# A change to a kernel

A Trainium2 kernel in Tile. Each change is traced through the code before it is run; then its result is given, and at the end why.

## The inputs

From the reference program:

~~~python
D_MODEL = 1024
BATCH = 1
SEQ = 2048
DEPTH = 1
HEAD_DIM = 64
FOX_HEADS = 8
SB_HEADS = 4
POOL_GROUPS = 4
POOL_WINDOWS = (2, 4, 8, 16)
POOL_GROUP_DIM = 64
FOX_W = FOX_HEADS * HEAD_DIM
SB_W = SB_HEADS * HEAD_DIM
POOL_W = POOL_GROUPS * POOL_GROUP_DIM
D_MIX = FOX_W + POOL_W + SB_W
Q_BLOCK = 128
EPS = 1e-6
NEG = -1e30
IN_SPLITS = (
    FOX_W, FOX_W, FOX_W, FOX_W,
    FOX_HEADS,
    POOL_W, POOL_W,
    SB_W, SB_W, SB_W, SB_W,
)
D_IN = sum(IN_SPLITS)
kernel_name = "hybrid_fox_pool_stickbreak_parallel_heads"
_drawn_inputs = setup_inputs
def setup_inputs(seed: int = 0) -> dict:
    key = jax.random.key(seed)
    ks = jax.random.split(key, 10)
    x = jax.random.normal(ks[0], (BATCH, SEQ, D_MODEL), jnp.float32)
    norm_g = 1.0 + 0.02 * jax.random.normal(ks[1], (DEPTH, D_MODEL), jnp.float32)
    w_in = jax.random.normal(ks[2], (DEPTH, D_MODEL, D_IN), jnp.float32) * D_MODEL ** -0.5
    b_f = jax.random.uniform(ks[3], (DEPTH, FOX_HEADS), jnp.float32, 1.0, 4.0)
    q_norm_g = 1.0 + 0.02 * jax.random.normal(ks[4], (DEPTH, HEAD_DIM), jnp.float32)
    k_norm_g = 1.0 + 0.02 * jax.random.normal(ks[5], (DEPTH, HEAD_DIM), jnp.float32)
    w_pool = jax.random.normal(ks[6], (DEPTH, POOL_GROUPS, POOL_GROUP_DIM, POOL_GROUP_DIM), jnp.float32) * POOL_GROUP_DIM ** -0.5
    pool_scale = 1.0 + 0.02 * jax.random.normal(ks[7], (DEPTH, POOL_W), jnp.float32)
    w_out = jax.random.normal(ks[8], (DEPTH, D_MIX, D_MODEL), jnp.float32) * D_MIX ** -0.5
    return {"x": x, "norm_g": norm_g, "w_in": w_in, "b_f": b_f, "q_norm_g": q_norm_g,
            "k_norm_g": k_norm_g, "w_pool": w_pool, "pool_scale": pool_scale, "w_out": w_out}
def setup_inputs(seed=0):
    import zlib
    import numpy as np
    out = dict(_drawn_inputs(seed))
    spreads = {}
    factors = {'norm_g': 5.034, 'q_norm_g': 8.0, 'k_norm_g': 8.0, 'pool_scale': 8.0}
    for name, (base, spread) in spreads.items():
        noise = np.random.default_rng([zlib.crc32(name.encode()), seed]).standard_normal(out[name].shape)
        drawn = base * np.exp(spread * noise) if base else spread * noise
        out[name] = __import__('jax').numpy.asarray(drawn.astype(out[name].dtype))
    for name, factor in factors.items():
        out[name] = (out[name] * factor).astype(out[name].dtype)
    return out
~~~

## The kernel

This version passes the check below.

~~~python
import math
from contextlib import ExitStack
import concourse.bass as bass
import concourse.tile as tile
from concourse import mybir
from concourse._compat import with_exitstack
from concourse.masks import make_identity
F32 = mybir.dt.float32
F16 = mybir.dt.float16
BF16 = mybir.dt.bfloat16
AF = mybir.ActivationFunctionType
ALU = mybir.AluOpType
AX = mybir.AxisListType
PSUM = bass.MemoryType.PSUM
DRAM = bass.MemoryType.DRAM
P = 128
KT = 8
D = 1024
HD = 64
NH = 4
EPS = 1e-6
HS = 1024.0
WS = 32768.0
QS = 4096.0
PS = 16384.0
BS = 1024.0
NEG = -2.0 ** 120
LB = 5
LEAD = 10
DEPTH = 3
TB = 5
PB = 5
FHIA = "sv"
FHIB = "v"
FLO = "gg"
SHI = "sv"
SLO = "gg"
SA = "v"
LX = 3
PAT = [9, 9, 10, 10, 11, 11, 12, 12, 13, 13, 14, 14, 15, 15, 15, 15]
XTRA = 32
LEAD0 = 8
LEADS = {}
VB = 5
GB = 1
XD = 8
HQ = "yyyyyyyy"
HF = 3
LAH = (1, 1, 1, 1, 1)
XB = 2
HPX = (0, 0, 0, 0, 0)
QB4 = "y"
QW = "y"
QPARK = "s"
QLX = "s"
QGAT = "s"
QCD = "g"
QSPR = "s"
QMIX = "y"
QOL = "s"
QOR = "s"
QOUT = "y"
PN = 4
MN = 2
ML = 1
OA = 1
IA = (1,)
IB = (0, 15)
IS = (0, 15)
IO = (0,)
M1 = 2
M2 = 1
M3 = 3
M4 = 1
HOOK = 3
X1 = 1
X0 = 2
PBK = 5
CU0 = 3
RO0 = 6
LTA = (16, 16, 20)
LTB = (16, 16, 20)
LTS = (10, 10, 10)
KB = 5
QB = 1
QNB = 1
QTB = 3
WINDOWS = (2, 4, 8, 16)
@with_exitstack
def hybrid(ctx: ExitStack, tc, xN, w_in, w_out, ng, b_f, qg, kg, w_pool, p_scale, bands, out):
    nc = tc.nc
    v, s, g, t, sy = nc.vector, nc.scalar, nc.gpsimd, nc.tensor, nc.sync
    S = xN.shape[0]
    NT = S // P
    CH = min(1024, S)
    const = ctx.enter_context(tc.tile_pool(name="const", bufs=1))
    wpl = ctx.enter_context(tc.tile_pool(name="wpl", bufs=KT))
    big = ctx.enter_context(tc.tile_pool(name="big", bufs=1))
    xp = ctx.enter_context(tc.tile_pool(name="xp", bufs=2))
    at = ctx.enter_context(tc.tile_pool(name="at", bufs=2))
    sm = ctx.enter_context(tc.tile_pool(name="sm", bufs=3))
    pj = ctx.enter_context(tc.tile_pool(name="pj", bufs=3, space=PSUM))
    ps = ctx.enter_context(tc.tile_pool(name="ps", bufs=2, space=PSUM))
    po = ctx.enter_context(tc.tile_pool(name="po", bufs=1, space=PSUM))
    def pick(pattern, k):
        return {"v": v, "g": g, "s": s}[pattern[k % len(pattern)]]
    def dq(k):
        return {"y": sy, "s": s, "g": g}[k]
    dr = ctx.enter_context(tc.tile_pool(name="dr", bufs=1, space=DRAM))
    mix = [dr.tile([P, D], F32, name=f"mix{j}", tag=f"mix{j}") for j in range(NT)]
    gat = [dr.tile([P, D], F32, name=f"gat{j}", tag=f"gat{j}") for j in range(NT)]
    xTd = [dr.tile([P, 2, KT, P], F16, name=f"xTd{j}", tag=f"xTd{j}") for j in range(NT)]
    cd = [dr.tile([8, P], F32, name=f"cd{j}", tag=f"cd{j}") for j in range(NT)]
    s.preload_act_table_set("natural_log_exp_and_others")
    ident = const.tile([P, P], F32, name="ident")
    make_identity(nc, ident)
    ones = const.tile([P, P], F32, name="ones")
    g.memset(ones, 1.0)
    tri = const.tile([P, P], F32, name="tri")
    g.affine_select(tri, ones, [[-1, P]], ALU.is_ge, 0.0, base=0, channel_multiplier=1)
    id16 = const.tile([P, P], BF16, name="id16")
    g.tensor_copy(id16, ident)
    zero = at.tile([P, P], BF16, name="zero", tag="oa")
    g.memset(zero, 0.0)
    cmask = const.tile([P, P], BF16, name="cmask")
    g.affine_select(cmask, zero, [[1, P]], ALU.is_ge, NEG, base=0, channel_multiplier=-1)
    ngt = const.tile([P, KT], F32, name="ngt")
    bft = const.tile([P, 8], F32, name="bft")
    qgt = const.tile([P, HD], F32, name="qgt")
    kgt = const.tile([P, HD], F32, name="kgt")
    gain = const.tile([P, HD], F32, name="gain")
    gmax = const.tile([P, 1], F32, name="gmax")
    ginv = const.tile([P, 1], F32, name="ginv")
    c1 = const.tile([P, 1], F32, name="c1")
    c1i = const.tile([P, 1], F32, name="c1i")
    def gains():
        v.tensor_tensor(gain, qgt, kgt, ALU.mult)
        v.tensor_reduce(gmax, gain, AX.X, ALU.max, apply_absolute_value=True)
        v.tensor_scalar(gmax, gmax, 1e-20, None, ALU.max, ALU.bypass)
        v.reciprocal(ginv, gmax)
        v.tensor_scalar(gain, gain, ginv[:, 0:1], None, ALU.mult, ALU.bypass)
        v.tensor_scalar(c1, gmax, 1.0 / (8.0 * QS * QS), None, ALU.mult, ALU.bypass)
        v.reciprocal(c1i, c1)
    tiny = const.tile([P, 1], F32, name="tiny")
    g.memset(tiny, 1e-30)
    nsum = const.tile([P, 8], F32, name="nsum")
    g.memset(nsum, 0.0)
    def rsqrt(y, a, n, tag):
        l_ = sm.tile([P, n], F32, name=f"l_{tag}", tag=f"rs{n}")
        s.activation(l_, a, AF.Ln)
        s.activation(y, l_, AF.Exp, scale=-0.5)
        q_ = sm.tile([P, n], F32, name=f"q_{tag}", tag=f"rs{n}")
        v.tensor_tensor(q_, y, y, ALU.mult)
        v.tensor_tensor(q_, q_, a, ALU.mult)
        v.tensor_scalar(q_, q_, -0.5, 1.5, ALU.mult, ALU.add)
        v.tensor_tensor(y, y, q_, ALU.mult)
    class Weights:
        def __init__(self, name, src, c0, widths, gains):
            self.name, self.src, self.c0, self.widths, self.gains = name, src, c0, widths, gains
            self.n = sum(widths)
            self.fa = const.tile([P, KT * len(widths)], F32, name=f"fa{name}")
            self.nf = KT * len(widths)
        def raw(self, kt, a, what):
            c = self.c0 + sum(self.widths[:a])
            wr = xp.tile([P, self.widths[a]], F32, name=f"{what}{self.name}_{kt}_{a}", tag="raw", bufs=LX)
            dq(QW).dma_start(wr, self.src[kt * P:(kt + 1) * P, c:c + self.widths[a]])
            return wr
        def measure(self, kt):
            for a, n in enumerate(self.widths):
                wr = self.raw(kt, a, "wm")
                junk = at.tile([P, n], BF16, name=f"jk{self.name}_{kt}_{a}", tag="pp", bufs=PB)
                acc = self.fa[:, a * KT + kt:a * KT + kt + 1]
                s.activation(junk, wr, AF.Square, scale=ngt[:, kt:kt + 1] if self.gains else 1.0, accum_out=acc)
        def scale(self):
            nm = self.name
            fs = sm.tile([P, 2], F32, name=f"fs{nm}", tag="fs", bufs=1)
            g.memset(fs, 0.0)
            v.tensor_reduce(fs[:, 0:1], self.fa[:, 0:self.nf], AX.X, ALU.add)
            pb = ps.tile([P, 1024], F32, name=f"pb{nm}", tag="sp")
            t.matmul(pb[:, 0:2], ones, fs, start=True, stop=True)
            sw = const.tile([P, 1], F32, name=f"sw{nm}")
            s.activation(sw, pb[:, 0:1], AF.Ln, bias=tiny[:, 0:1])
            s.activation(sw, sw, AF.Exp, scale=-0.5)
            v.tensor_scalar(sw, sw, WS, None, ALU.mult, ALU.bypass)
            iw = const.tile([P, 1], F32, name=f"iw{nm}")
            v.reciprocal(iw, sw)
            ks = const.tile([P, KT], F32, name=f"ks{nm}")
            if self.gains:
                v.tensor_scalar(iw, iw, 1.0 / HS, None, ALU.mult, ALU.bypass)
                v.tensor_scalar(ks, ngt, sw[:, 0:1], None, ALU.mult, ALU.bypass)
            else:
                v.tensor_copy(ks, sw.broadcast_to([P, KT]))
            self.ks, self.iw, self.sw = ks, iw, sw
        def load(self, into):
            self.w = []
            for kt in range(KT):
                row = []
                for a, n in enumerate(self.widths):
                    wr = self.raw(kt, a, "wr")
                    wt = into(kt, a)
                    sc = self.ks[:, kt:kt + 1]
                    s.activation(wt[:, 0, :], wr, AF.Copy, scale=sc)
                    v.scalar_tensor_tensor(wt[:, 1, :], wr, sc, wt[:, 0, :], ALU.mult, ALU.subtract)
                    row.append(wt)
                self.w.append(row)
                yield kt
        def slots(self, kt, a):
            if a:
                return const.tile([P, 2, self.widths[a]], F16, name=f"w{self.name}_{kt}_{a}")
            return wpl.tile([P, 2, self.widths[a]], F16, name=f"w{self.name}_{kt}", tag="w")
        def fetch(self, kt):
            n = self.widths[0]
            if kt == 0:
                self.held = big.tile([P, KT, n], F32, name="held", tag="aux")
                self.heldf = at.tile([P, KT, self.widths[1]], F32, name="heldf", tag="qn", bufs=QNB)
                s.dma_start(self.heldf, self.src[:, self.c0 + n:self.c0 + self.n].rearrange("(k p) c -> p k c", p=P))
                self.raw = lambda kt, a, what: self.heldf[:, kt] if a else self.held[:, kt]
            sy.dma_start(self.held[:, kt], self.src[kt * P:(kt + 1) * P, self.c0:self.c0 + n])
        def weigh(self, kt, eng):
            held = self.held[:, kt]
            junk = at.tile([P, self.widths[0]], BF16, name=f"jh_{kt}", tag="pp", bufs=PB)
            acc = self.fa[:, kt:kt + 1]
            if eng is s:
                s.activation(junk, held, AF.Square, scale=ngt[:, kt:kt + 1], accum_out=acc)
            else:
                v.tensor_tensor_reduce(junk, held, held, self.g2[:, kt:kt + 1], 0.0, ALU.mult, ALU.add, acc)
        def weigh_few(self):
            self.g2 = sm.tile([P, KT], F32, name="g2", tag="g2", bufs=1)
            v.tensor_tensor(self.g2, ngt, ngt, ALU.mult)
            jf = sm.tile([P, KT, 8], F32, name="jf", tag="jf", bufs=1)
            v.tensor_tensor(jf, self.heldf, ngt.unsqueeze(2).broadcast_to([P, KT, 8]), ALU.mult)
            v.tensor_tensor(jf, jf, jf, ALU.mult)
            v.tensor_reduce(self.fa[:, KT:KT + 1], jf, AX.XY, ALU.add)
    def project(psum, x, w, a, c0, n):
        for kt in range(KT):
            wt = w.w[kt][a]
            for i, (xa, wa) in enumerate(((0, 0), (0, 1), (1, 0))):
                t.matmul(psum, x[:, xa, kt, :], wt[:, wa, c0:c0 + n], start=(kt == 0 and i == 0), stop=(kt == KT - 1 and i == 2))
            yield
    def together(gens, extra=None):
        for kt in range(KT):
            if extra:
                next(extra)
            for gen in gens:
                next(gen)
                yield
    def pairs16(hi, lo, src, scale):
        s.activation(hi, src, AF.Copy, scale=scale)
        v.scalar_tensor_tensor(lo, src, scale, hi, ALU.mult, ALU.subtract)
    def rows_of(j):
        xn = xp.tile([P, D], F32, name=f"xn{j}", tag="raw", bufs=LX)
        sy.dma_start(xn, xN[j * P:(j + 1) * P, :])
        return xn
    def squares(j, xn):
        junk = at.tile([P, D], BF16, name=f"xj{j}", tag="pp", bufs=PB)
        ssq = sm.tile([P, 1], F32, name=f"ssq{j}", tag="ssq")
        s.activation(junk, xn, AF.Square, accum_out=ssq)
        return ssq
    def unit_of(j, ssq):
        v.tensor_scalar(ssq, ssq, 1.0 / D, EPS, ALU.mult, ALU.add)
        r = sm.tile([P, 1], F32, name=f"r{j}", tag="r")
        rsqrt(r, ssq, 1, f"x{j}")
        v.tensor_scalar(r, r, HS, None, ALU.mult, ALU.bypass)
        return r
    def make_x(j, rows=None):
        if rows is None:
            xn = rows_of(j)
            rows = xn, unit_of(j, squares(j, xn))
        xn, r = rows
        return transpose_rows(xn, r, f"x{j}", j)
    def transpose_rows(src, scale, tag, park=None):
        pp = at.tile([P, 2 * D], F16, name=f"pp{tag}", tag="pp", bufs=PB)
        pairs16(pp[:, 0:D], pp[:, D:2 * D], src, scale[:, 0:1])
        x = xp.tile([P, 2, KT, P], F16, name=f"xT{tag}", tag="xT", bufs=XB)
        sy.dma_start_transpose(x.rearrange("p a k t -> p (a k) t"), pp)
        if park is not None:
            keep_x(park, x)
        return x
    def keep_x(j, x):
        dq(QPARK).dma_start(xTd[j], x)
    def load_x(j, ph):
        x = xp.tile([P, 2, KT, P], F16, name=f"xT{ph}{j}", tag="xT", bufs=XB)
        dq(QLX).dma_start(x, xTd[j])
        return x
    def chunks(base):
        c0 = base
        while c0 < S:
            e = min(S, (c0 // CH + 1) * CH)
            yield c0, e
            c0 = e
    def scores(h, qT, Kc, c0, c1_, tag, mask):
        sp = ps.tile([P, 1024], F32, name=f"sp{tag}", tag="sp")
        off = c0 % CH
        b = c0
        while b < c1_:
            e = min(c1_, (b // 512 + 1) * 512)
            m_ = mask and b == c0
            for a in range(2):
                t.matmul(sp[:, b - c0 + off:e - c0 + off], qT[:, a * NH + h, :], Kc[b // 512][:, h, b % 512:b % 512 + e - b], start=(a == 0), stop=(a == 1 and not m_))
            if m_:
                t.matmul(sp[:, off:off + P], id16, cmask, start=False, stop=True)
            b = e
        return sp[:, off:off + c1_ - c0]
    def split_t(p32, n, tag, hi_eng, lo_eng):
        pp = at.tile([P, 2 * CH], F16, name=f"pp{tag}", tag="pp", bufs=PB)
        hi, lo = pp[:, 0:n], pp[:, n:2 * n]
        if hi_eng is s:
            s.copy(hi, p32)
        else:
            hi_eng.tensor_copy(hi, p32)
        lo_eng.tensor_tensor(lo, p32, hi, ALU.subtract)
        tt = at.tile([P, 2 * CH // P, P], F16, name=f"tt{tag}", tag="tt", bufs=TB)
        sy.dma_start_transpose(tt[:, :2 * n // P, :], pp[:, :2 * n])
        return tt
    def pv(o, h, parts, Vc):
        first = True
        for n_, (c0, c1_, tt) in enumerate(parts):
            nb = (c1_ - c0) // P
            for b in range(nb):
                jj = c0 // P + b
                vt = Vc[jj // 4][:, jj % 4, h, :]
                last = n_ == len(parts) - 1 and b == nb - 1
                t.matmul(o[:, 0:P], tt[:, b, :], vt, start=first, stop=False)
                t.matmul(o[:, 0:HD], tt[:, nb + b, :], vt[:, 0:HD], start=False, stop=last)
                first = False
    def heads(ap):
        return ap.rearrange("p (h d) -> p h d", h=NH)
    def stacks(tag, j, qsrc, ksrc, sc, Kc):
        qs = at.tile([P, 2, NH, P], F16, name=f"qs{tag}", tag="qs", bufs=QB)
        ks = at.tile([P, NH, P], F16, name=f"ks{tag}", tag="ks")
        qh, ql = qs[:, 0, :, 0:HD], qs[:, 0, :, HD:P]
        pairs16(ks[:, :, 0:HD], ks[:, :, HD:P], heads(ksrc), sc)
        pairs16(qh, ql, heads(qsrc), sc)
        v.tensor_copy(qs[:, 1, :, HD:P], qh)
        v.tensor_copy(qs[:, 1, :, 0:HD], ql)
        qT = at.tile([P, 2 * NH, P], F16, name=f"qT{tag}", tag="qT", bufs=QTB)
        if j % 4 == 3:
            Kc[j // 4] = big.tile([P, NH, 512], F16, name=f"K{tag}", tag="K", bufs=KB)
        o_ = (j % 4) * P
        sy.dma_start_transpose(Kc[j // 4][:, :, o_:o_ + P], ks.rearrange("p h d -> p (h d)"))
        sy.dma_start_transpose(qT, qs.rearrange("p a h d -> p (a h d)"))
        return qT
    def values(ph, i, j, Vc, src):
        if i % 4 == 0:
            Vc[j // 4] = big.tile([P, 4, NH, P], F16, name=f"V{ph}_{i}", tag="V", bufs=VB)
        vt = Vc[j // 4][:, j % 4, :, :]
        pairs16(vt[:, :, 0:HD], vt[:, :, HD:P], heads(src), 1.0 / WS)
    ring = [0]
    def keep_gate(ph, i, j, src, iw, c):
        if ph == "p" or ph == "s" and i > 2:
            gt = phases[3].spare(2 + ring[0] % 5)
            ring[0] += 1
        else:
            gt = at.tile([P, 256], F32, name=f"gt{ph}_{i}", tag="gt", bufs=GB)
        s.activation(gt, src, AF.Copy, scale=iw[:, 0:1])
        dq(QGAT).dma_start(gat[j][:, c:c + 256], gt)
    class Fox:
        def __init__(self, ph, w, cols):
            self.ph, self.w, self.cols = ph, w, cols
            self.first = ph == "a"
            self.col = 0 if self.first else 256
            self.Vc = {}
            self.ctx = {}
            self.late = None
        def start(self):
            ph = self.ph
            self.Kc = {}
            self.negc = big.tile([P, NH, S], F32, name=f"negc{ph}", tag="aux")
            iw = self.w.iw
            self.i2 = const.tile([P, 1], F32, name=f"i2{ph}")
            v.tensor_scalar(self.i2, iw, iw[:, 0:1], 1.0 / HD, ALU.mult, ALU.mult)
            self.iq = const.tile([P, 1], F32, name=f"iq{ph}")
            v.tensor_scalar(self.iq, iw, QS, None, ALU.mult, ALU.bypass)
            self.iv = const.tile([P, 1], F32, name=f"iv{ph}")
            v.tensor_scalar(self.iv, iw, WS, None, ALU.mult, ALU.bypass)
        def x(self, i):
            j = NT - 1 - i
            return make_x(j) if self.first else load_x(j, self.ph)
        def forget(self, i, j, x, cff):
            pf = pj.tile([P, 512], F32, name=f"pf{i}", tag="pj")
            for _ in project(pf[:, 0:8], x, self.w, 1, cff, 8):
                pass
            return pf, self.logs(i, pf)
        def logs(self, i, pf, scale=None):
            u = sm.tile([P, 8], F32, name=f"u{i}", tag="u")
            v.scalar_tensor_tensor(u, pf[:, 0:8], (self.w.iw if scale is None else scale)[:, 0:1], bft, ALU.mult, ALU.add)
            e = sm.tile([P, 8], F32, name=f"e{i}", tag="e")
            s.activation(e, u, AF.Abs)
            s.activation(e, e, AF.Exp, scale=-1.0)
            w1 = sm.tile([P, 8], F32, name=f"w1{i}", tag="w1")
            v.tensor_scalar(w1, e, 1.0, None, ALU.add, ALU.bypass)
            lw = sm.tile([P, 8], F32, name=f"lw{i}", tag="lw")
            s.activation(lw, w1, AF.Ln)
            v.scalar_tensor_tensor(w1, w1, 1.0, e, ALU.subtract, ALU.subtract)
            v.tensor_tensor(lw, lw, w1, ALU.subtract)
            v.tensor_scalar(u, u, -1.0, 0.0, ALU.mult, ALU.max)
            nl = sm.tile([P, 8], F32, name=f"nl{i}", tag="nl")
            v.tensor_tensor(nl, lw, u, ALU.add)
            v.tensor_scalar(nl, nl, c1i[:, 0:1], None, ALU.mult, ALU.bypass)
            return nl
        def cumulate(self, i, j, pf, nl):
            t.matmul(pf[:, 64:72], tri, nl, start=True, stop=False)
            t.matmul(pf[:, 64:72], ones, nsum, start=False, stop=True)
            v.tensor_tensor(nsum, nsum, nl, ALU.add)
            cn = sm.tile([P, 8], F32, name=f"cn{i}", tag="cn")
            v.tensor_copy(cn, pf[:, 64:72])
            return pf, cn
        def rows(self, i, j, pf, cn):
            t.transpose(pf[0:8, 128:256], cn, ident)
            cr = sm.tile([8, P], F32, name=f"cr{i}", tag="cr")
            v.tensor_copy(cr, pf[0:8, 128:256])
            dq(QCD).dma_start(cd[j], cr)
        def begin(self, xn):
            self.pf0 = po.tile([P, 512], F32, name="pf0", tag="o")
            self.both = ps.tile([P, 1024], F32, name="pqkv0", tag="sp")
            xt = ps.tile([P, 1024], F32, name="xt0", tag="sp")
            for kt in range(KT):
                t.transpose(xt[:, kt * P:(kt + 1) * P], xn[:, kt * P:(kt + 1) * P], ident)
            self.xg = at.tile([P, KT, P], F32, name="xg0", tag="tt", bufs=TB)
            v.tensor_tensor(self.xg, xt.rearrange("p (k b) -> p k b", k=KT), ngt.unsqueeze(2).broadcast_to([P, KT, P]), ALU.mult)
        def direct(self, kt):
            w = self.w
            edge = dict(start=kt == 0, stop=kt == KT - 1)
            t.matmul(self.pf0[:, 0:8], self.xg[:, kt], w.heldf[:, kt], **edge)
            for c in (0, 512):
                t.matmul(self.both[:, c:c + 512], self.xg[:, kt], w.held[:, kt, c:c + 512], **edge)
        def rescale(self, r):
            rr = sm.tile([P, 1], F32, name="r0", tag="r0", bufs=1)
            v.tensor_scalar(rr, r, 1.0 / HS, None, ALU.mult, ALU.bypass)
            f0 = sm.tile([P, 1], F32, name="f0", tag="f0", bufs=1)
            v.tensor_scalar(f0, r, self.w.sw[:, 0:1], None, ALU.mult, ALU.bypass)
            self.qkv0 = at.tile([P, 1024], F32, name="qkv0", tag="L", bufs=LB)
            s.activation(self.qkv0[:, 0:512], self.both[:, 0:512], AF.Copy, scale=f0[:, 0:1])
            s.activation(self.qkv0[:, 512:1024], self.both[:, 512:1024], AF.Copy, scale=f0[:, 0:1])
            self.late = (self.pf0, self.logs(0, self.pf0, rr), 0)
        def opened(self):
            j = NT - 1
            pqk, pvg = self.qkv0[:, 0:512], self.qkv0[:, 512:1024]
            self.ctx[0] = self.normed(0, j, pqk)
            values(self.ph, 0, j, self.Vc, pvg[:, 0:256])
            keep_gate(self.ph, 0, j, pvg[:, 256:512], self.w.iw, 0)
        def belated(self, n):
            if self.late and n == CU0:
                pf, nl, i = self.late
                self.pfc = self.cumulate(i, NT - 1 - i, pf, nl)
            elif self.late and n == RO0:
                i = self.late[2]
                self.rows(i, NT - 1 - i, *self.pfc)
                self.spread(NT - 1 - i)
                self.late = None
        def spread(self, j):
            h0 = 0 if self.first else NH
            blk = slice(j * P, (j + 1) * P)
            dq(QSPR).dma_start(self.negc[:, :, blk], cd[j][h0:h0 + NH, :].partition_broadcast(P))
        def proj(self, i, x):
            ph, w = self.ph, self.w
            j = NT - 1 - i
            cq, cv, cff = self.cols
            h0 = 0 if self.first else NH
            if self.first and i == 0:
                for _ in range(16):
                    yield
                return
            pqk = pj.tile([P, 512], F32, name=f"pqk{ph}_{i}", tag="pj")
            if i in (IA if self.first else IB):
                pvg = pj.tile([P, 512], F32, name=f"pvg{ph}_{i}", tag="pj")
                extra = None
                if cff is not None:
                    pf = pj.tile([P, 512], F32, name=f"pf{i}", tag="pj")
                    extra = project(pf[:, 0:8], x, w, 1, cff, 8)
                n = 0
                for _ in together([project(pqk, x, w, 0, cq, 512), project(pvg, x, w, 0, cv, 512)], extra):
                    n += 1
                    self.belated(n)
                    yield
                if cff is not None:
                    nl = self.logs(i, pf)
                    self.late = (pf, nl, i)
                self.ctx[i] = self.normed(i, j, pqk)
                if cff is None:
                    self.spread(j)
                values(ph, i, j, self.Vc, pvg[:, 0:256])
                keep_gate(ph, i, j, pvg[:, 256:512], w.iw, h0 * HD)
                return
            if cff is not None:
                pf, nl = self.forget(i, j, x, cff)
            n = 0
            for _ in project(pqk, x, w, 0, cq, 512):
                n += 1
                self.belated(n)
                yield
            if cff is not None:
                pf, cn = self.cumulate(i, j, pf, nl)
            qT = self.normed(i, j, pqk)
            pvg = pj.tile([P, 512], F32, name=f"pvg{ph}_{i}", tag="pj")
            n = 0
            for _ in project(pvg, x, w, 0, cv, 512):
                n += 1
                if n == 3 and cff is not None:
                    self.rows(i, j, pf, cn)
                yield
            self.spread(j)
            values(ph, i, j, self.Vc, pvg[:, 0:256])
            keep_gate(ph, i, j, pvg[:, 256:512], w.iw, h0 * HD)
            self.ctx[i] = qT
        def normed(self, i, j, pqk):
            ph = self.ph
            qn = at.tile([P, 512], F32, name=f"qn{ph}_{i}", tag="qn", bufs=QNB)
            s.activation(qn, pqk, AF.Square)
            ss = sm.tile([P, 8], F32, name=f"ss{ph}_{i}", tag="ss")
            v.tensor_reduce(ss, qn.rearrange("p (h d) -> p h d", d=HD), AX.X, ALU.add)
            v.tensor_scalar(ss, ss, self.i2[:, 0:1], EPS, ALU.mult, ALU.add)
            f = sm.tile([P, 8], F32, name=f"f{ph}_{i}", tag="f")
            rsqrt(f, ss, 8, f"qk{ph}_{i}")
            v.tensor_scalar(f, f, self.iq[:, 0:1], None, ALU.mult, ALU.bypass)
            v.tensor_tensor(qn.rearrange("p (h d) -> p h d", d=HD), pqk.rearrange("p (h d) -> p h d", d=HD),
                            f.unsqueeze(2).broadcast_to([P, 2 * NH, HD]), ALU.mult)
            g.tensor_tensor(heads(qn[:, 256:512]), heads(qn[:, 256:512]), gain.unsqueeze(1).broadcast_to([P, NH, HD]), ALU.mult)
            return stacks(f"{ph}_{i}", j, qn[:, 0:256], qn[:, 256:512], 1.0, self.Kc)
        def qk(self, i, h):
            ph, negc = self.ph, self.negc
            j = NT - 1 - i
            qT = self.ctx[i]
            cs = list(chunks(j * P))
            n_ = len(cs)
            mm = sm.tile([P, 2], F32, name=f"mm{ph}_{i}_{h}", tag="mm")
            ls = []
            for a, (c0, c1_) in enumerate(cs):
                tag = f"{ph}_{i}_{h}_{a}"
                sp = scores(h, qT, self.Kc, c0, c1_, tag, a == 0)
                lt = at.tile([P, CH], F32, name=f"L{tag}", tag="L", bufs=LB)
                lt = lt[:, :c1_ - c0]
                v.tensor_tensor_reduce(lt, sp, negc[:, h, c0:c1_], c1[:, 0:1], 4 * NEG if a == 0 else mm[:, a - 1:a],
                                       ALU.add, ALU.max, mm[:, a:a + 1])
                ls.append(lt)
            nm = sm.tile([P, 1], F32, name=f"nm{ph}_{i}_{h}", tag="nm")
            v.tensor_scalar(nm, mm[:, n_ - 1:n_], -1.0, math.log(PS), ALU.mult, ALU.add)
            la = sm.tile([P, 2], F32, name=f"la{ph}_{i}_{h}", tag="la")
            parts = []
            for a, (c0, c1_) in enumerate(cs):
                s.activation(ls[a], ls[a], AF.Exp, bias=nm[:, 0:1], accum_out=la[:, a:a + 1])
                tt = split_t(ls[a], c1_ - c0, f"{ph}_{i}_{h}_{a}", pick(FHIA if ph == "a" else FHIB, h + a), pick(FLO, h + a))
                parts.append((c0, c1_, tt))
            if n_ == 2:
                v.tensor_tensor(la[:, 0:1], la[:, 0:1], la[:, 1:2], ALU.add)
            rl = sm.tile([P, 1], F32, name=f"rl{ph}_{i}_{h}", tag="rl", bufs=6)
            v.reciprocal(rl, la[:, 0:1])
            v.tensor_tensor(rl, rl, self.iv, ALU.mult)
            return parts, rl
        def pv(self, i, h, parts, rl):
            j = NT - 1 - i
            if h == 0:
                self.om = at.tile([P, 256], F32, name=f"om{self.ph}_{i}", tag="om")
            self.finish(self.om, h, parts, rl, f"{self.ph}_{i}_{h}")
            if h == NH - 1:
                c = self.col
                dq(QMIX).dma_start(mix[j][:, c:c + 256], self.om)
        def finish(self, om, h, parts, scale, tag):
            o = po.tile([P, 512], F32, name=f"o{tag}", tag="o")
            pv(o, h, parts, self.Vc)
            oa = at.tile([P, HD], F32, name=f"oa{tag}", tag="oa")
            s.activation(oa, o[:, 0:HD], AF.Copy, scale=scale[:, 0:1])
            v.scalar_tensor_tensor(om[:, h * HD:(h + 1) * HD], o[:, HD:P], scale[:, 0:1], oa, ALU.mult, ALU.add)
    class Stick(Fox):
        def __init__(self, w):
            self.ph, self.w = "s", w
            self.Vc, self.ctx, self.late = {}, {}, None
            self.first = False
            self.col = 768
        def start(self):
            iw = self.w.iw
            self.Kc = {}
            self.c2 = const.tile([P, 1], F32, name="c2")
            v.tensor_scalar(self.c2, iw, iw[:, 0:1], WS * WS / 8.0, ALU.mult, ALU.mult)
            self.nc2 = const.tile([P, 1], F32, name="nc2")
            v.tensor_scalar(self.nc2, self.c2, -1.0, None, ALU.mult, ALU.bypass)
            self.io = const.tile([P, 1], F32, name="io")
            v.tensor_scalar(self.io, iw, WS / PS, None, ALU.mult, ALU.bypass)
        def proj(self, i, x):
            w = self.w
            j = NT - 1 - i
            pqk = pj.tile([P, 512], F32, name=f"pqks_{i}", tag="pj")
            if i in IS:
                pvg = pj.tile([P, 512], F32, name=f"pvgs_{i}", tag="pj")
                yield from together([project(pqk, x, w, 0, 0, 512), project(pvg, x, w, 0, 512, 512)])
            else:
                yield from project(pqk, x, w, 0, 0, 512)
            qT = stacks(f"s_{i}", j, pqk[:, 0:256], pqk[:, 256:512], 1.0 / WS, self.Kc)
            if i not in IS:
                pvg = pj.tile([P, 512], F32, name=f"pvgs_{i}", tag="pj")
                yield from project(pvg, x, w, 0, 512, 512)
            values("s", i, j, self.Vc, pvg[:, 0:256])
            keep_gate("s", i, j, pvg[:, 256:512], w.iw, 768)
            self.ctx[i] = qT
        def qk(self, i, h):
            j = NT - 1 - i
            qT = self.ctx[i]
            parts = []
            rprev = None
            for a, (c0, c1_) in enumerate(chunks(j * P)):
                tag = f"s_{i}_{h}_{a}"
                n = c1_ - c0
                sp = scores(h, qT, self.Kc, c0, c1_, tag, False)
                beta = at.tile([P, CH], F32, name=f"be{tag}", tag="L", bufs=LB)
                s.activation(beta[:, :n], sp, AF.Sigmoid, scale=self.c2[:, 0:1])
                rr = at.tile([P, CH + 1], F32, name=f"rr{tag}", tag="L", bufs=LB)
                gg = rr[:, 1:n + 1]
                s.activation(gg, sp, AF.Sigmoid, scale=self.nc2[:, 0:1])
                if a == 0:
                    g.affine_select(beta[:, 0:P], beta[:, 0:P], [[1, P]], ALU.is_gt, 0.0, base=0, channel_multiplier=-1)
                    g.affine_select(gg[:, 0:P], gg[:, 0:P], [[1, P]], ALU.is_gt, 1.0, base=0, channel_multiplier=-1)
                if rprev is None:
                    g.memset(rr[:, 0:1], PS)
                    init = PS
                else:
                    g.tensor_copy(rr[:, 0:1], rprev)
                    init = rprev
                v.tensor_tensor_scan(gg, gg, gg, init, ALU.mult, ALU.bypass)
                rprev = rr[:, n:n + 1]
                pick(SA, h + a).tensor_tensor(beta[:, :n], beta[:, :n], rr[:, 0:n], ALU.mult)
                tt = split_t(beta[:, :n], n, tag, pick(SHI, h + a), pick(SLO, h + a))
                parts.append((c0, c1_, tt))
            return parts, self.io
    class Pool:
        ph = "p"
        def __init__(self, w):
            self.w = w
            self.px = {}
        def x(self, i):
            return load_x(NT - 1 - i, "p")
        def fetch(self):
            self.bt = self.aux[:, 8192:10240].rearrange("p (a k b) -> p a k b", a=4, k=4)
            self.wpt = self.aux[:, 10240:10752].bitcast(F32).rearrange("p (a b) -> p a b", a=2)
            self.pst = self.aux[:, 10752:11264].bitcast(F32)
            dq(QB4).dma_start(self.aux[:, 8192:10240].rearrange("p (a b) -> p a b", a=16), bands)
            dq(QB4).dma_start(self.wpt, w_pool)
            dq(QB4).dma_start(self.pst, p_scale.partition_broadcast(P))
        def start(self):
            iw = self.w.iw
            v.tensor_scalar(self.pst, self.pst, iw[:, 0:1], WS / BS, ALU.mult, ALU.mult)
        def proj(self, i, x):
            w = self.w
            j = NT - 1 - i
            pp = pj.tile([P, 512], F32, name=f"pp_{i}", tag="pj")
            n = 0
            for _ in project(pp, x, w, 0, 0, 512):
                n += 1
                if n == PN and i > 0:
                    self.pool(i - 1)
                elif n == MN and i > ML:
                    self.mixp(i - 1 - ML)
                yield
            o_ = 11264 + 512 * (i % 3)
            pxh, pxl = self.aux[:, o_:o_ + 256], self.aux[:, o_ + 256:o_ + 512]
            pairs16(pxh, pxl, pp[:, 0:256], 1.0 / WS)
            keep_gate("p", i, j, pp[:, 256:512], w.iw, 512)
            self.px[i] = (pxh, pxl)
        def spare(self, k):
            o_ = 12800 + 512 * k
            return self.aux[:, o_:o_ + 512].bitcast(F32)
        def pool(self, i):
            pxh, pxl = self.px[i]
            if i:
                prh, prl = self.px[i - 1]
                terms = ((pxh, 0), (pxl, 0), (prh, 1), (prl, 1))
            else:
                terms = ((pxh, 2), (pxl, 2), (pxh, 3))
            pw = pj.tile([P, 512], F32, name=f"pw_{i}", tag="pj")
            for k in range(4):
                o_ = (k % 2) * HD
                dst = pw[o_:o_ + HD, (k // 2) * P:(k // 2) * P + P]
                kc = slice(k * HD, (k + 1) * HD)
                for n, (px, b) in enumerate(terms):
                    t.matmul(dst, px[:, kc], self.bt[:, b, k, :], start=n == 0, stop=n == len(terms) - 1)
            s.copy(self.spare(i % 2), pw[:, 0:256])
        def mixp(self, i):
            j = NT - 1 - i
            pws = self.spare(i % 2)
            py = pj.tile([P, 512], F32, name=f"py_{i}", tag="pj")
            for k in range(2):
                t.matmul(py[:, k * P:(k + 1) * P], pws[:, k * P:(k + 1) * P], self.wpt[:, k, :], start=True, stop=True)
            ym = at.tile([P, 256], F32, name=f"ym_{i}", tag="om")
            v.tensor_tensor(ym, py[:, 0:256], self.pst, ALU.mult)
            dq(QMIX).dma_start(mix[j][:, 512:768], ym)
    class Out:
        ph = "o"
        def __init__(self, w):
            self.w = w
            self.sc = {}
        def start(self):
            pass
        def x(self, i):
            j = NT - 1 - i
            mt = xp.tile([P, D], F32, name=f"mt_{i}", tag="raw", bufs=LX)
            dq(QOL).dma_start(mt, mix[j])
            gt = at.tile([P, D], F32, name=f"go_{i}", tag="L", bufs=LB)
            dq(QOL).dma_start(gt, gat[j])
            sg = at.tile([P, D], F32, name=f"sg_{i}", tag="L", bufs=LB)
            s.activation(sg, gt, AF.Sigmoid)
            g.tensor_tensor(mt, mt, gt, ALU.mult)
            mx = sm.tile([P, 1], F32, name=f"mx_{i}", tag="mx")
            v.tensor_tensor(mt, mt, sg, ALU.mult)
            v.tensor_reduce(mx, mt, AX.X, ALU.max, apply_absolute_value=True)
            v.tensor_scalar(mx, mx, 1e-30, None, ALU.max, ALU.bypass)
            inv = sm.tile([P, 1], F32, name=f"inv_{i}", tag="inv")
            v.reciprocal(inv, mx)
            v.tensor_scalar(inv, inv, WS, None, ALU.mult, ALU.bypass)
            un = sm.tile([P, 1], F32, name=f"un_{i}", tag="un", bufs=4)
            v.reciprocal(un, inv)
            v.tensor_tensor(un, un, self.w.iw, ALU.mult)
            self.sc[i] = un
            return transpose_rows(mt, inv, f"m{i}")
        def proj(self, i, x):
            j = NT - 1 - i
            xn = at.tile([P, D], F32, name=f"xr_{i}", tag="L", bufs=LB)
            dq(QOR).dma_start(xn, xN[j * P:(j + 1) * P, :])
            un = self.sc.pop(i)
            if i in IO:
                prs = [pj.tile([P, 512], F32, name=f"pr_{i}_{k}", tag="pj") for k in range(2)]
                yield from together([project(prs[k], x, self.w, 0, k * 512, 512) for k in range(2)])
            for k in range(2):
                if i in IO:
                    pr = prs[k]
                else:
                    pr = pj.tile([P, 512], F32, name=f"pr_{i}_{k}", tag="pj")
                    yield from project(pr, x, self.w, 0, k * 512, 512)
                c = slice(k * 512, (k + 1) * 512)
                v.scalar_tensor_tensor(xn[:, c], pr, un[:, 0:1], xn[:, c], ALU.mult, ALU.add)
            dq(QOUT).dma_start(out[j * P:(j + 1) * P, :], xn)
    ws = [Weights("a", w_in, 0, [1024, 8], True), Weights("b", w_in, 1032, [1024], True),
          Weights("s", w_in, 2056, [1024], True),
          Weights("p", w_in, 3080, [512], True), Weights("o", w_out, 0, [1024], False)]
    phases = [Fox("a", ws[0], (0, 512, 0)), Fox("b", ws[1], (0, 512, None)), Stick(ws[2]), Pool(ws[3]), Out(ws[4])]
    def load_weights(n):
        w = ws[n]
        if n == 3:
            aux = big.tile([P, 16384], F16, name="auxp", tag="aux")
            phases[3].aux = aux
            wp = aux[:, 0:8192].rearrange("p (k a n) -> p k a n", k=KT, a=2)
            for _ in w.load(lambda kt, a: wp[:, kt]):
                pass
            phases[3].fetch()
        else:
            for _ in w.load(w.slots):
                pass
    NA = 3
    SEG = (16, 16, 16, 8, 16)
    units = [(n, i) for n in range(2) for i in range(NT)]
    for i in range(NT):
        units.append((2, i))
        units += [(3, p) for p in range(NT) if PAT[p] == i * 16 // NT]
    units += [(4, i) for i in range(NT)]
    at_seg = [0]
    for n, i in units:
        at_seg.append(at_seg[-1] + SEG[n])
    xs = {}
    made = [0]
    def need_x(u):
        while made[0] <= min(u, len(units) - 1):
            n, i = units[made[0]]
            with tc.high_priority(offset=HPX[n]):
                xs[made[0]] = phases[n].x(i)
            made[0] += 1
    def tail():
        if ML:
            phases[3].mixp(NT - 2)
        yield
        phases[3].pool(NT - 1)
        yield
        yield
        phases[3].mixp(NT - 1)
        yield
    def with_tail(gen):
        tl = tail()
        for n, _ in enumerate(gen):
            if n % 3 == 1:
                next(tl, 0)
            yield
    def projections():
        for u, (n, i) in enumerate(units):
            need_x(u + (2 if units[u + 2:u + 3] == [(4, 0)] and OA else LAH[n]))
            if i == 0 and n:
                phases[n].start()
            gen = phases[n].proj(i, xs.pop(u))
            yield from with_tail(gen) if (n, i) == (4, 0) else gen
            if i == NT - 1 and n < 3:
                load_weights((1, 2, 4)[n])
            if n == 2 and i == 1:
                load_weights(3)
    def opening():
        w, ph = ws[0], phases[0]
        w.nf = KT + 1
        last, prev = NT - 1, NT - 2
        with tc.manual_schedule():
            x0 = rows_of(last)
            s.dma_start(ngt, ng)
            for kt in range(KT):
                w.fetch(kt)
                if kt == X1:
                    x1 = rows_of(prev)
            s.dma_start(bft, b_f.partition_broadcast(P))
            s.dma_start(qgt, qg.partition_broadcast(P))
            s.dma_start(kgt, kg.partition_broadcast(P))
            s0 = squares(last, x0)
            ph.begin(x0)
            w.weigh(0, s)
            w.weigh_few()
            r0 = unit_of(last, s0)
            w.weigh(1, s)
            s1 = squares(prev, x1)
            w.weigh(2, v)
            w.weigh(3, s)
            r1 = unit_of(prev, s1)
            w.weigh(4, v)
            xs[1] = transpose_rows(x1, r1, f"x{prev}")
            w.weigh(5, s)
            w.weigh(6, v)
            w.weigh(7, s)
            gains()
            for kt in range(KT):
                if kt == PBK:
                    w.scale()
                ph.direct(kt)
            if PBK == KT:
                w.scale()
            ph.start()
            for kt in w.load(w.slots):
                if kt == HOOK:
                    ph.rescale(r0)
        ph.opened()
        keep_x(prev, xs[1])
        xs[0] = make_x(last, (x0, r0))
        made[0] = 2
    stream = projections()
    done = [0]
    def advance(k):
        while done[0] <= k:
            if next(stream, 0) == 0:
                done[0] = 1 << 30
                return
            done[0] += 1
    pending = []
    def drain(n):
        while len(pending) > n:
            ph_, i_, h_, parts, sc = pending.pop(0)
            ph_.pv(i_, h_, parts, sc)
    plan = [(n, i) for n in range(NA) for i in range(NT)]
    done_at = [at_seg[units.index(u) + 1] for u in plan]
    goal = [done_at[min(k + 1, len(plan) - 1)] + LEADS.get(k, (LTA, LTB, LTS)[k // NT][k % NT - NT] if k % NT >= NT - 3 else LEAD) for k in range(len(plan))]
    goal[-1] = at_seg[units.index((4, 0))] + XTRA
    jobs = {}
    for m, (n, i0) in enumerate(((0, M1), (1, M2), (1, M3), (2, M4)), 1):
        for kt in range(KT + 1):
            jobs.setdefault((n, min(NT - 1, i0 + kt + 2 * (kt == KT))), []).append((m, kt))
    with tc.manual_schedule(engines={mybir.EngineType.PE}):
        opening()
        for k, (n, i) in enumerate(plan):
            ph = phases[n]
            base = max(done_at[k], goal[k - 1] if k else done_at[0] + LEAD0)
            advance(base)
            for h in range(NH):
                pending.append((ph, i, h, *ph.qk(i, h)))
                advance(base + (goal[k] - base) * (h + 1) // NH)
                drain(DEPTH)
            ph.ctx.pop(i)
            for m, kt in jobs.get((n, i), ()):
                if kt < KT:
                    ws[m].measure(kt)
                else:
                    ws[m].scale()
        while pending:
            advance(done[0] + XD)
            drain(len(pending) - 1)
        advance(at_seg[-1])
def _bands():
    import numpy as np
    cur, prev, first = (np.zeros((P, 4, P), np.float32) for _ in range(3))
    for k, w in enumerate(WINDOWS):
        for q in range(P):
            cur[q:min(P, q + w), k, q] = 1.0 / w
            prev[:max(0, q + w - P), k, q] = 1.0 / w
            n = min(P - q, w)
            first[q:q + n, k, q] = np.float32(1.0) / np.float32(n)
            cur[q, k, q] -= 1.0
            first[q, k, q] -= 1.0
    cur, prev, first = cur * np.float32(BS), prev * np.float32(BS), first * np.float32(BS)
    hi = first.astype(np.float16)
    lo = (first - hi.astype(np.float32)).astype(np.float16)
    return np.concatenate([cur.astype(np.float16), prev.astype(np.float16), hi, lo], axis=1)
def _columns():
    import numpy as np
    r = np.arange
    fq, fk, fv, fg, ff = (r(0, 512), r(512, 1024), r(1024, 1536), r(1536, 2048), r(2048, 2056))
    px, pg = r(2056, 2312), r(2312, 2568)
    sb = r(2568, 3592)
    a, b = slice(0, 256), slice(256, 512)
    return np.concatenate([fq[a], fk[a], fv[a], fg[a], ff, fq[b], fk[b], fv[b], fg[b], sb, px, pg])
def kernel(**inputs):
    import numpy as np
    import concourse.bacc as bacc
    from concourse.bass_utils import run_bass_kernel_spmd
    a = {k: np.asarray(x) for k, x in inputs.items()}
    S = a["x"].shape[1]
    w_pool = np.zeros((P, 2, P), np.float32)
    for k in range(4):
        o_ = k % 2 * HD
        w_pool[o_:o_ + HD, k // 2, o_:o_ + HD] = a["w_pool"][0][k]
    arrays = {
        "xN": a["x"][0, ::-1],
        "w_in": a["w_in"][0][:, _columns()],
        "w_out": a["w_out"][0],
        "ng": a["norm_g"][0].reshape(KT, P).T,
        "b_f": a["b_f"][0],
        "qg": a["q_norm_g"][0],
        "kg": a["k_norm_g"][0],
        "w_pool": w_pool,
        "p_scale": a["pool_scale"][0],
        "bands": _bands(),
    }
    nc = bacc.Bacc("TRN2", target_bir_lowering=False, num_devices=1)
    feed, args = {}, []
    for name, arr in arrays.items():
        arr = np.ascontiguousarray(arr)
        feed[f"in_{name}_dram"] = arr
        args.append(nc.dram_tensor(f"in_{name}_dram", arr.shape, mybir.dt.from_np(arr.dtype), kind="ExternalInput").ap())
    args.append(nc.dram_tensor("out_0_dram", (S, D), F32, kind="ExternalOutput").ap())
    with tile.TileContext(nc) as tc:
        hybrid(tc, *args)
    r = run_bass_kernel_spmd(nc, [feed], core_ids=[0])
    return r.results[0]["out_0_dram"][::-1].reshape(1, S, D)
~~~

## The check

Each version is built for the chip and then run in the instruction-level simulator with its race detector on. The run must end, and the outputs must be finite and agree with the reference within bounds. A version can fail by a data race, a semaphore race, a deadlock, NaN or inf, wrong values, a read of memory that it has not written, or a refusal by the build. The simulator fills memory that was never written with NaN and refuses most reads of bytes that still belong to an earlier tile. Tile gives a tile its slot at its first write; tiles of one tag take their slots in the order in which the code first writes them, while other ready work may be reordered; a deadlock over slots is found when the kernel is built.

## Change 1, to the kernel above

~~~diff
--- before.py
+++ after.py
@@ -39,7 +39,7 @@
 LX = 3
 PAT = [9, 9, 10, 10, 11, 11, 12, 12, 13, 13, 14, 14, 15, 15, 15, 15]
 XTRA = 32
-LEAD0 = 8
+LEAD0 = 9
 LEADS = {}
 VB = 5
 GB = 1
@@ -72,12 +72,13 @@
 M2 = 1
 M3 = 3
 M4 = 1
-HOOK = 3
+HOOK = 4
+HOOK2 = 7
 X1 = 1
 X0 = 2
 PBK = 5
-CU0 = 3
-RO0 = 6
+CU0 = 5
+RO0 = 7
 LTA = (16, 16, 20)
 LTB = (16, 16, 20)
 LTS = (10, 10, 10)
@@ -212,13 +213,13 @@
             n = self.widths[0]
             if kt == 0:
                 self.held = big.tile([P, KT, n], F32, name="held", tag="aux")
-                self.heldf = at.tile([P, KT, self.widths[1]], F32, name="heldf", tag="qn", bufs=QNB)
+                self.heldf = sm.tile([P, KT, self.widths[1]], F32, name="heldf", tag="heldf", bufs=1)
                 s.dma_start(self.heldf, self.src[:, self.c0 + n:self.c0 + self.n].rearrange("(k p) c -> p k c", p=P))
                 self.raw = lambda kt, a, what: self.heldf[:, kt] if a else self.held[:, kt]
             sy.dma_start(self.held[:, kt], self.src[kt * P:(kt + 1) * P, self.c0:self.c0 + n])
         def weigh(self, kt, eng):
             held = self.held[:, kt]
-            junk = at.tile([P, self.widths[0]], BF16, name=f"jh_{kt}", tag="pp", bufs=PB)
+            junk = at.tile([P, self.widths[0]], BF16, name=f"jh_{kt}", tag="L", bufs=LB) if eng is s else at.tile([P, self.widths[0]], BF16, name=f"jh_{kt}", tag="pp", bufs=PB)
             acc = self.fa[:, kt:kt + 1]
             if eng is s:
                 s.activation(junk, held, AF.Square, scale=ngt[:, kt:kt + 1], accum_out=acc)
@@ -227,7 +228,7 @@
         def weigh_few(self):
             self.g2 = sm.tile([P, KT], F32, name="g2", tag="g2", bufs=1)
             v.tensor_tensor(self.g2, ngt, ngt, ALU.mult)
-            jf = sm.tile([P, KT, 8], F32, name="jf", tag="jf", bufs=1)
+            jf = at.tile([P, KT, 8], F32, name="jf", tag="oa")
             v.tensor_tensor(jf, self.heldf, ngt.unsqueeze(2).broadcast_to([P, KT, 8]), ALU.mult)
             v.tensor_tensor(jf, jf, jf, ALU.mult)
             v.tensor_reduce(self.fa[:, KT:KT + 1], jf, AX.XY, ALU.add)
@@ -365,14 +366,17 @@
         def start(self):
             ph = self.ph
             self.Kc = {}
-            self.negc = big.tile([P, NH, S], F32, name=f"negc{ph}", tag="aux")
             iw = self.w.iw
+            if not self.first:
+                self.room()
             self.i2 = const.tile([P, 1], F32, name=f"i2{ph}")
             v.tensor_scalar(self.i2, iw, iw[:, 0:1], 1.0 / HD, ALU.mult, ALU.mult)
             self.iq = const.tile([P, 1], F32, name=f"iq{ph}")
             v.tensor_scalar(self.iq, iw, QS, None, ALU.mult, ALU.bypass)
             self.iv = const.tile([P, 1], F32, name=f"iv{ph}")
             v.tensor_scalar(self.iv, iw, WS, None, ALU.mult, ALU.bypass)
+        def room(self):
+            self.negc = big.tile([P, NH, S], F32, name=f"negc{self.ph}", tag="aux")
         def x(self, i):
             j = NT - 1 - i
             return make_x(j) if self.first else load_x(j, self.ph)
@@ -808,6 +812,7 @@
             r0 = unit_of(last, s0)
             w.weigh(1, s)
             s1 = squares(prev, x1)
+            gains()
             w.weigh(2, v)
             w.weigh(3, s)
             r1 = unit_of(prev, s1)
@@ -816,7 +821,6 @@
             w.weigh(5, s)
             w.weigh(6, v)
             w.weigh(7, s)
-            gains()
             for kt in range(KT):
                 if kt == PBK:
                     w.scale()
@@ -827,10 +831,12 @@
             for kt in w.load(w.slots):
                 if kt == HOOK:
                     ph.rescale(r0)
-        ph.opened()
-        keep_x(prev, xs[1])
-        xs[0] = make_x(last, (x0, r0))
-        made[0] = 2
+                    ph.opened()
+                if kt == HOOK2:
+                    keep_x(prev, xs[1])
+                    xs[0] = make_x(last, (x0, r0))
+                    made[0] = 2
+        ph.room()
     stream = projections()
     done = [0]
     def advance(k):
~~~

### Trace

1. The diff in order.
   - `LEAD0` goes 8→9: steps advanced before the first score block.
   - `HOOK` 3→4, new `HOOK2` = 7, `CU0` 3→5, `RO0` 6→7: positions in the load loop and in projection.
   - `heldf` leaves tag `qn` (one slot) for its own `sm` tag, one slot.
   - ScalarE junk of `weigh` goes from tag `pp` to tag `L`.
   - `jf` goes from its own `sm` tag to `oa` in `at`, two slots.
   - The `negc` tile (tag `aux`) moves from `start` into `room()`; Fox b calls it in `start`, Fox a after the opening.
   - `gains()` moves ahead of `w.weigh(2, v)`.
   - `ph.opened()`, `keep_x` and `make_x(last, ...)` move inside the load loop, under the full manual schedule.

2. Space. `heldf` is [128, 8, 8] F32, 256 B per partition, and adds 256 B to `sm`. `jf` was 256 B in `sm` and leaves. In `oa` the other tiles are `zero` (128 BF16, 256 B) and `oa` (64 F32, 256 B), so the slot stays 256 B. The tag `L` is 4100 B wide because of `rr`, and the junk is 1024 BF16 = 2048 B. `qn` keeps 2048 B. Net growth is zero.

3. Why `heldf` had to be looked at: `opened()` now runs at kt=4, and `normed` writes `qn`, tag `qn`, with `QNB = 1`. The load loop still reads `self.heldf[:, kt]` through `self.raw` for kt=5, 6, 7. Would ScalarE wait for a slot whose last readers stand behind it in its own manual order? It would if `heldf` were still in `qn`. The new line `self.heldf = sm.tile(..., tag="heldf", bufs=1)` puts it elsewhere, and `qn0` is the first tile of its tag. That cycle does not exist.

4. The same question for `aux`. `held` owns the only slot of `aux`, and loads kt=5..7 read it after `opened`. Does `opened` write `negc`? It calls `normed`, `values` and `keep_gate`; none touches `negc`. The first write is `spread(15)` in `belated` at `n == RO0` of unit 1, after `ph.room()` has set the attribute. By then all readers of `held` (weigh, `direct`, load) are earlier in program order. `qk` reads `self.negc` later still. Fox b reaches `room()` through `if not self.first`, and Stick has its own `start`. No missing attribute.

5. Tag `L` during the opening. ScalarE junks are kt=0, 1, 3, 5, 7: five tiles in five slots. `qkv0` is the sixth and takes a junk slot after that junk's only write. Both writers are ScalarE, in order, and no junk is read. `qkv0` is then read by `pairs16`, the square, the VectorE multiply and the gate copy, with no other `L` tile needed during the opening. Tag `pp` now carries two `squares` junks, the VectorE junks 2, 4, 6, and the pairs of x14 and x15, each with finite, earlier readers.

6. Tag `oa`: `zero` is first written by `g.memset(zero, 0.0)` and read by the `cmask` select on GpSimd, with no dependence on the opening. `jf` gets the second slot. The later `oa` tiles wait for releases already met. Closed.

7. `gains()` early. It reads `qgt` and `kgt`. Their DMAs are issued on the ScalarE queue before `squares(last, x0)`, and no later instruction is needed to feed them. It writes `gain`, `c1`, `c1i`. First readers are `logs` (`c1i`) in `rescale` and `normed` (`gain`), both at kt=4, after the producers.

8. Values needed by `opened` at kt=4. `self.qkv0` is written by `rescale(r0)` on the preceding line. `i2`, `iq`, `iv` come from `ph.start()`, and `w.iw` and `w.sw` from `w.scale()` at kt=5 of the direct loop. All precede the load loop. The scaling: `qkv0` = raw product × r·sw, where r carries `HS`, as the normal path's product does. The move does not alter the arithmetic.

9. Could in-order queues cross? ScalarE at kt=4: weight copy, `rescale` (waits for `both`, produced by `direct`, which needs no loaded weight), `normed`, `pairs16`, gate copy and gate DMA. VectorE: the residual of kt=4, `logs`, the reduce, rsqrt pieces, the q/k multiply. GpSimd: the gain multiply on `qn`. ScalarE's `pairs16` for keys waits for GpSimd, which waits for VectorE, which waits for earlier ScalarE results only. Each exchange goes forward in program order. SyncE: held loads, x14 transpose, K and qT transposes, then the x15 transpose at kt=7; each waits on earlier code. `qs` (one slot), `gt` (one slot), K and V are first tiles of their tags, so no release is awaited.

10. kt=7: `keep_x(prev, xs[1])` reads x14 and parks it; `make_x` takes the second `xT` slot (`XB = 2`). x0 still holds one of three `raw` slots and `load` uses no `raw`, since `self.raw` is the lambda. `r0` is in tag `r` with three slots, of which two are taken. xT of unit 2 needs x15's slot, freed by its parking DMA. `made[0] = 2` is set because load yields kt=7. The PE receives no instruction from any moved call.

11. Belated counts. Unit 0 yields 16 times. In unit 1 `together` counts n=1..16, with cumulate at 5 and rows plus spread at 7, so these are issued while producing step 23. The first `qk` follows `advance(25)` (16 + 9), so `negc` block 15 is written before it is read. Unit 1's own late work happens in unit 2's eight-step projection at n=5 and 7, before `self.cumulate(2)`: `nsum` order holds. Step 39 precedes base 42 for block 14.

12. PSUM with the later release. `pf0` holds the sole `o` slot until the copy after its transpose at step 23; the first `finish` comes after four heads have been queued, past 25. For `pf1`, the `pj` slots are `pf1`, `pf2` and `pqk2` until n=7 of unit 2; `pvg2` is written only after n=8, so `pf1`'s rows stand ahead of it on the PE. `both` is released by `rescale` before the first scores need the second `sp` slot. Writes in one bank after the log read are tracked; the Trainium skill on PSUM says `first_mm` clears bits, not data, and `cn` uses only columns 64:72, freshly accumulated.

13. Forecast: the riskiest access is `normed`'s write of `qn` at kt=4 while `heldf` and `held` are still being read. It is closed by `heldf`'s own tag and by `negc` being first written only in unit 1. No fault was found, so a pass is expected, with residual risk in the tighter manual order.

Verdict before the run: it passes the check (chance of passing: 90 in 100).

### Result

The version passed the check.

## Why change 1 passed

A near version read memory that it had not written, or went out of bounds:

~~~text
RuntimeError: Attempt to read data for sbuf tensor negca_439 (id: 99) accessed memory that's potentially conflicting with
  - held_191 (line 215, id: 29)
~~~

From that version to this one:

~~~diff
--- before.py
+++ after.py
@@ -40,5 +40,5 @@
 PAT = [9, 9, 10, 10, 11, 11, 12, 12, 13, 13, 14, 14, 15, 15, 15, 15]
 XTRA = 32
-LEAD0 = 11
+LEAD0 = 9
 LEADS = {}
 VB = 5
@@ -79,5 +79,5 @@
 PBK = 5
 CU0 = 5
-RO0 = 9
+RO0 = 7
 LTA = (16, 16, 20)
 LTB = (16, 16, 20)
~~~

The easiest place to break is the step at which `belated` fires. Unit 1 is in `IA`, so its loop counts n to 16, but unit 2 counts only the eight yields of `project`. Unit 1's own late work is done in unit 2, so `elif self.late and n == RO0` needs `RO0` of at most 8. `RO0 = 7` meets that: `rows` and `spread` run at steps 23 and 39, before the score bases 25 and 42. With `CU0 = 5` the accumulation comes first, and `self.late = None` ends it.

The near version has `RO0 = 9`. Unit 0's spread still fires in unit 1, at step 25, inside its `LEAD0 = 11`. Unit 1's never fires in the eight-step projections of the following units, so the block of `negc` for j = 14 is never written. `qk` of unit 1 reads `negc[:, h, c0:c1_]` from that block. The `aux` slot still carries `held` there, which is the pair named by the message, `negca_439` and `held_191`. The block is not named, so 14 is likely. The loop count comes from the code, the refusal from the message.

On a chip. No chip run of this version is shown, and a pass in the simulator leaves that open.

The trace in hindsight. The forecast was right. Step 11 decided it: it counts eight steps in unit 2's projection and places the late work at n=5 and 7, step 39 before base 42. The recount gives the same: 16 + 7 = 23, 16 + 9 = 25, 32 + 7 = 39, 32 + 10 = 42. Step 13 ranks the `qn` write as riskiest, whereas the near run failed through the limit that step 11 had counted. The result settles the doubt left in step 13 about the tighter manual order, as far as the build and simulator go.

To carry over. When a constant sets the step at which deferred work fires inside a generator loop, compare it with the shortest loop that must reach it, and check that the work writes its block before the first read.
